# Regrouping the adaLN and sample-attention matmuls into longer bursts, with new yield schedules and earlier weight prefetch

A Trainium2 kernel in Tile, reviewed for correctness before it was run.

## The reference

~~~python
import math
import jax, jax.numpy as jnp
from jax import lax
import numpy as np
D_MODEL = 2048
BATCH = 1
SEQ = 1024
DEPTH = 1
DEC_BATCH = 8
DEC_SEQ = 8
PAST_LEN = 4096
PAGE_SIZE = 128
D_MIX = D_MODEL
HEAD_DIM_A = 64
D_A = (3 * D_MIX) // 8
H_A = D_A // HEAD_DIM_A
D_B = D_MIX // 4
G_B = 4
C_B = D_B // G_B
CHUNK_B = 128
D_C = D_MIX - D_A - D_B
DH_C = 128
H_C = D_C // DH_C
CHUNK_C = 128
CONV_W = 4
PATTERNS = ((128, 1), (512, 4), (2048, 16))
WIN_MAX = 2048
BLK_A = 128
N_BUCKETS = 32
MAX_DIST = 2048
EPS = 1e-6
_SIZES = (D_A, D_A, D_A, D_A, D_B, D_B, D_B, 2 * D_C, D_C, D_C, D_C, H_C, H_C)
D_IN = sum(_SIZES)
SPLIT_IDX = tuple(int(s) for s in np.cumsum(_SIZES)[:-1])
kernel_name = 'hybrid_dilated_gmlp_mlstm_decoder_step'
def _rmsnorm(x, g):
    xf = x.astype(jnp.float32)
    y = xf * lax.rsqrt(jnp.mean(xf * xf, axis=-1, keepdims=True) + EPS)
    return (y * g.astype(jnp.float32)).astype(x.dtype)
def _t5_bucket(dist):
    max_exact = N_BUCKETS // 2
    df = jnp.maximum(dist, 1).astype(jnp.float32)
    large = max_exact + (jnp.log(df / max_exact) / math.log(MAX_DIST / max_exact)
                         * (N_BUCKETS - max_exact)).astype(jnp.int32)
    return jnp.where(dist < max_exact, dist, jnp.minimum(large, N_BUCKETS - 1))
def _combine(outs, lses):
    w = jax.nn.softmax(jnp.stack(lses), axis=0)
    return jnp.einsum('pbsh,pbshd->bshd', w, jnp.stack(outs))
def _dilated_attn_prompt(q, k, v, rel_bias):
    B, S, H, Dh = q.shape
    outs, lses = [], []
    for win, dil in PATTERNS:
        n_back = win // dil
        blk = BLK_A
        nb = -(-S // (dil * blk))
        sp = nb * blk * dil
        padw = ((0, 0), (0, sp - S), (0, 0), (0, 0))
        qs = jnp.pad(q, padw).reshape(B, nb, blk, dil, H, Dh)
        ks = jnp.pad(k, padw).reshape(B, nb, blk, dil, H, Dh)
        vs = jnp.pad(v, padw).reshape(B, nb, blk, dil, H, Dh)
        prev = ((0, 0), (1, 0), (0, 0), (0, 0), (0, 0), (0, 0))
        kk = jnp.concatenate([jnp.pad(ks, prev)[:, :-1], ks], axis=2)
        vv = jnp.concatenate([jnp.pad(vs, prev)[:, :-1], vs], axis=2)
        qi = jnp.arange(blk)[:, None]
        ki = jnp.arange(2 * blk)[None, :]
        j = qi + blk - ki
        band = (j >= 0) & (j <= n_back)
        first = (jnp.arange(nb) == 0)[:, None, None] & (ki < blk)[None]
        mask = band[None] & ~first
        bias = rel_bias[_t5_bucket(jnp.clip(j, 0, n_back) * dil)].astype(jnp.float32).transpose(2, 0, 1)
        s = jnp.einsum('bnqrhd,bnkrhd->bnrhqk', qs, kk).astype(jnp.float32) + bias
        s = jnp.where(mask[None, :, None, None], s, -jnp.inf)
        lse = jax.nn.logsumexp(s, axis=-1)
        p = jnp.exp(s - lse[..., None])
        o = jnp.einsum('bnrhqk,bnkrhd->bnqrhd', p, vv.astype(jnp.float32))
        outs.append(o.reshape(B, sp, H, Dh)[:, :S])
        lses.append(lse.transpose(0, 1, 4, 2, 3).reshape(B, sp, H)[:, :S])
    return _combine(outs, lses)
def _dilated_attn_sample(q, k_all, v_all, rel_bias, n_past):
    T = q.shape[1]
    outs, lses = [], []
    for win, dil in PATTERNS:
        jj = jnp.arange(win // dil + 1)
        idx = n_past + jnp.arange(T)[:, None] - jj[None, :] * dil
        valid = idx >= 0
        idx = jnp.maximum(idx, 0)
        kg = k_all[:, idx]
        vg = v_all[:, idx]
        bias = rel_bias[_t5_bucket(jj * dil)].astype(jnp.float32).T
        s = jnp.einsum('bthd,btjhd->bthj', q, kg).astype(jnp.float32) + bias[None, None]
        s = jnp.where(valid[None, :, None, :], s, -jnp.inf)
        lse = jax.nn.logsumexp(s, axis=-1)
        p = jnp.exp(s - lse[..., None])
        outs.append(jnp.einsum('bthj,btjhd->bthd', p, vg.astype(jnp.float32)))
        lses.append(lse)
    return _combine(outs, lses)
def _sgu(u, vn, w_s, b_s):
    B, S, _ = u.shape
    L = min(CHUNK_B, S)
    nc = S // L
    w = jnp.tril(w_s[:, :L, :L])
    vg = vn.reshape(B, nc, L, G_B, C_B)
    mix = jnp.einsum('gts,bnsgc->bntgc', w, vg) + b_s[:, :L].T[None, None, :, :, None]
    return u * mix.reshape(B, S, D_B).astype(u.dtype)
def _mlstm(q, k, v, i_pre, f_pre, C0, n0, m0):
    B, S, H, D = q.shape
    L = min(CHUNK_C, S)
    nc = S // L
    f32 = jnp.float32
    q = q.astype(f32)
    k = k.astype(f32) * (D ** -0.5)
    v = v.astype(f32)
    ig = i_pre.astype(f32)
    logf = jax.nn.log_sigmoid(f_pre.astype(f32))
    def chunks(a):
        return a.reshape((B, nc, L) + a.shape[2:]).swapaxes(0, 1)
    causal = jnp.tril(jnp.ones((L, L), dtype=bool))
    def step(carry, inp):
        C, n, m = carry
        qc, kc, vc, ic, fc = inp
        bh = jnp.cumsum(fc, axis=1).transpose(0, 2, 1)
        ih = ic.transpose(0, 2, 1)
        dlog = jnp.where(causal, bh[:, :, :, None] - bh[:, :, None, :] + ih[:, :, None, :], -jnp.inf)
        inter = bh + m[:, :, None]
        mt = jnp.maximum(inter, jnp.max(dlog, axis=-1))
        a = jnp.exp(dlog - mt[..., None]) * jnp.einsum('bthd,bshd->bhts', qc, kc)
        w_inter = jnp.exp(inter - mt)
        num = (jnp.einsum('bhts,bshd->bthd', a, vc)
               + w_inter.transpose(0, 2, 1)[..., None] * jnp.einsum('bhkv,bthk->bthv', C, qc))
        den = jnp.sum(a, axis=-1) + w_inter * jnp.einsum('bhk,bthk->bht', n, qc)
        denom = jnp.maximum(jnp.abs(den), jnp.exp(-mt))
        h = num / denom.transpose(0, 2, 1)[..., None]
        bl = bh[:, :, -1]
        g = bl[:, :, None] - bh + ih
        m_new = jnp.maximum(bl + m, jnp.max(g, axis=-1))
        ws = jnp.exp(g - m_new[..., None])
        wc = jnp.exp(bl + m - m_new)
        C_new = wc[..., None, None] * C + jnp.einsum('bhs,bshk,bshv->bhkv', ws, kc, vc)
        n_new = wc[..., None] * n + jnp.einsum('bhs,bshk->bhk', ws, kc)
        return (C_new, n_new, m_new), h
    init = (C0.astype(f32), n0.astype(f32), m0.astype(f32))
    (Cf, nf, mf), hs = lax.scan(step, init, (chunks(q), chunks(k), chunks(v), chunks(ig), chunks(logf)))
    return hs.swapaxes(0, 1).reshape(B, S, H, D), Cf, nf, mf
def _layer(x, c, norm_g, ada_w, ada_b, w_in, qn_g, kn_g, sgu_g, sgu_w, sgu_b, conv_w, conv_b,
           f_bias, i_bias, hn_g, w_out, rel_bias,
           k_buf=None, v_buf=None, conv_buf=None, C0=None, n0=None, m0=None):
    B, S, _ = x.shape
    dt = x.dtype
    f32 = jnp.float32
    mod = jax.nn.silu(c.astype(f32)) @ ada_w.astype(f32) + ada_b.astype(f32)
    shift, scale, gate = jnp.split(mod, 3, axis=-1)
    h = (_rmsnorm(x, norm_g).astype(f32) * (1.0 + scale[:, None]) + shift[:, None]).astype(dt)
    proj = h @ w_in
    (q_a, k_a, v_a, z_a, u_b, v_b, z_b, qk_c, v_c, o_c, z_c, i_c, f_c) = jnp.split(proj, SPLIT_IDX, axis=-1)
    q = _rmsnorm(q_a.reshape(B, S, H_A, HEAD_DIM_A), qn_g) * (HEAD_DIM_A ** -0.5)
    k = _rmsnorm(k_a.reshape(B, S, H_A, HEAD_DIM_A), kn_g)
    v = v_a.reshape(B, S, H_A, HEAD_DIM_A)
    if k_buf is None:
        attn = _dilated_attn_prompt(q, k, v, rel_bias)
        wkeep = min(WIN_MAX, S)
        new_k, new_v = k[:, S - wkeep:], v[:, S - wkeep:]
    else:
        k_all = jnp.concatenate([k_buf.astype(k.dtype), k], axis=1)
        v_all = jnp.concatenate([v_buf.astype(v.dtype), v], axis=1)
        attn = _dilated_attn_sample(q, k_all, v_all, rel_bias, k_buf.shape[1])
        new_k, new_v = k, v
    y_a = attn.reshape(B, S, D_A).astype(dt) * jax.nn.silu(z_a)
    vn = _rmsnorm(v_b, sgu_g)
    y_b = _sgu(u_b, vn, sgu_w, sgu_b) * jax.nn.silu(z_b)
    if conv_buf is None:
        conv_buf = jnp.zeros((B, CONV_W - 1, 2 * D_C), dt)
    xp = jnp.concatenate([conv_buf.astype(qk_c.dtype), qk_c], axis=1)
    qk = conv_b
    for j in range(CONV_W):
        qk = qk + conv_w[j] * xp[:, j:j + S]
    q_c, k_c = jnp.split(jax.nn.silu(qk), 2, axis=-1)
    new_conv = xp[:, -(CONV_W - 1):]
    if C0 is None:
        C0 = jnp.zeros((B, H_C, DH_C, DH_C), f32)
        n0 = jnp.zeros((B, H_C, DH_C), f32)
        m0 = jnp.zeros((B, H_C), f32)
    hc, Cn, nn_, mn = _mlstm(q_c.reshape(B, S, H_C, DH_C), k_c.reshape(B, S, H_C, DH_C),
                             v_c.reshape(B, S, H_C, DH_C), i_c + i_bias, f_c + f_bias, C0, n0, m0)
    hc = _rmsnorm(hc, hn_g.reshape(H_C, DH_C))
    y_c = (hc.reshape(B, S, D_C) * jax.nn.sigmoid(o_c.astype(f32)) * jax.nn.silu(z_c.astype(f32))).astype(dt)
    y = jnp.concatenate([y_a, y_b, y_c], axis=-1) @ w_out
    x = x + (gate[:, None] * y.astype(f32)).astype(dt)
    return x, new_k, new_v, vn, new_conv, Cn, nn_, mn
def setup_inputs(seed: int = 0) -> dict:
    key = jax.random.key(seed)
    ks = jax.random.split(key, 26)
    f32 = jnp.float32
    def nrm(k, shape, s):
        return jax.random.normal(k, shape, f32) * s
    win_buf = min(WIN_MAX, PAST_LEN)
    ada_b = nrm(ks[13], (DEPTH, 3 * D_MODEL), 0.02).at[:, 2 * D_MODEL:].add(1.0)
    return {
        'x_prompt': nrm(ks[0], (BATCH, SEQ, D_MODEL), 1.0),
        'x_sample': nrm(ks[1], (DEC_BATCH, DEC_SEQ, D_MODEL), 1.0),
        'c_prompt': nrm(ks[2], (BATCH, D_MODEL), 1.0),
        'c_sample': nrm(ks[3], (DEC_BATCH, D_MODEL), 1.0),
        'cache_k_win': nrm(ks[4], (DEPTH, DEC_BATCH, win_buf, H_A, HEAD_DIM_A), 1.0),
        'cache_v_win': nrm(ks[5], (DEPTH, DEC_BATCH, win_buf, H_A, HEAD_DIM_A), 1.0),
        'state_conv': nrm(ks[6], (DEPTH, DEC_BATCH, CONV_W - 1, 2 * D_C), 1.0),
        'state_C': nrm(ks[7], (DEPTH, DEC_BATCH, H_C, DH_C, DH_C), 0.1),
        'state_n': nrm(ks[8], (DEPTH, DEC_BATCH, H_C, DH_C), 0.1),
        'state_m': nrm(ks[9], (DEPTH, DEC_BATCH, H_C), 1.0),
        'rel_bias': nrm(ks[10], (N_BUCKETS, H_A), 0.2),
        'norm_g': 1.0 + nrm(ks[11], (DEPTH, D_MODEL), 0.02),
        'ada_w': nrm(ks[12], (DEPTH, D_MODEL, 3 * D_MODEL), 0.1 * D_MODEL ** -0.5),
        'ada_b': ada_b,
        'w_in': nrm(ks[14], (DEPTH, D_MODEL, D_IN), D_MODEL ** -0.5),
        'qn_g': 1.0 + nrm(ks[15], (DEPTH, HEAD_DIM_A), 0.02),
        'kn_g': 1.0 + nrm(ks[16], (DEPTH, HEAD_DIM_A), 0.02),
        'sgu_g': 1.0 + nrm(ks[17], (DEPTH, D_B), 0.02),
        'sgu_w': nrm(ks[18], (DEPTH, G_B, CHUNK_B, CHUNK_B), CHUNK_B ** -0.5),
        'sgu_b': 1.0 + nrm(ks[19], (DEPTH, G_B, CHUNK_B), 0.02),
        'conv_w': nrm(ks[20], (DEPTH, CONV_W, 2 * D_C), CONV_W ** -0.5),
        'conv_b': nrm(ks[21], (DEPTH, 2 * D_C), 0.02),
        'f_bias': 3.0 + 3.0 * jax.random.uniform(ks[22], (DEPTH, H_C), f32),
        'i_bias': nrm(ks[23], (DEPTH, H_C), 0.1),
        'hn_g': 1.0 + nrm(ks[24], (DEPTH, D_C), 0.02),
        'w_out': nrm(ks[25], (DEPTH, D_MIX, D_MODEL), D_MIX ** -0.5),
    }
def reference(x_prompt, x_sample, c_prompt, c_sample, cache_k_win, cache_v_win, state_conv, state_C,
              state_n, state_m, rel_bias, norm_g, ada_w, ada_b, w_in, qn_g, kn_g, sgu_g, sgu_w, sgu_b,
              conv_w, conv_b, f_bias, i_bias, hn_g, w_out):
    xp, xs = x_prompt, x_sample
    p_k, p_v, p_conv, p_C, p_n, p_m = [], [], [], [], [], []
    s_k, s_v, s_sgu, s_conv, s_C, s_n, s_m = [], [], [], [], [], [], []
    for l in range(DEPTH):
        w = (norm_g[l], ada_w[l], ada_b[l], w_in[l], qn_g[l], kn_g[l], sgu_g[l], sgu_w[l], sgu_b[l],
             conv_w[l], conv_b[l], f_bias[l], i_bias[l], hn_g[l], w_out[l], rel_bias)
        xp, nk, nv, _, ncv, nC, nn_, nm = _layer(xp, c_prompt, *w)
        p_k.append(nk); p_v.append(nv); p_conv.append(ncv); p_C.append(nC); p_n.append(nn_); p_m.append(nm)
        xs, nk, nv, nsv, ncv, nC, nn_, nm = _layer(xs, c_sample, *w, cache_k_win[l], cache_v_win[l],
                                                  state_conv[l], state_C[l], state_n[l], state_m[l])
        s_k.append(nk); s_v.append(nv); s_sgu.append(nsv); s_conv.append(ncv)
        s_C.append(nC); s_n.append(nn_); s_m.append(nm)
    return (xp, xs,
            jnp.stack(p_k), jnp.stack(p_v), jnp.stack(p_conv), jnp.stack(p_C), jnp.stack(p_n), jnp.stack(p_m),
            jnp.stack(s_k), jnp.stack(s_v), jnp.stack(s_sgu), jnp.stack(s_conv), jnp.stack(s_C),
            jnp.stack(s_n), jnp.stack(s_m))
_first_inputs = setup_inputs
def setup_inputs(seed=0):
    import zlib
    import numpy as np
    out = dict(_first_inputs(seed))
    spreads = {}
    factors = {'rel_bias': 6.599, 'qn_g': 8.0, 'sgu_g': 2.952, 'sgu_b': 8.0, 'hn_g': 8.0}
    for name, (base, spread) in spreads.items():
        noise = np.random.default_rng([zlib.crc32(name.encode()), seed]).standard_normal(out[name].shape)
        drawn = base * np.exp(spread * noise) if base else spread * noise
        out[name] = __import__('jax').numpy.asarray(drawn.astype(out[name].dtype))
    for name, factor in factors.items():
        out[name] = (out[name] * factor).astype(out[name].dtype)
    return out
_narrow_inputs = setup_inputs
def setup_inputs(seed=0):
    out = dict(_narrow_inputs(seed))
    wider = {'qn_g': 12.0, 'sgu_g': 3.32, 'sgu_b': 4.36, 'hn_g': 6.22}
    for name, times in wider.items():
        mean = out[name].mean()
        out[name] = (mean + times * (out[name] - mean)).astype(out[name].dtype)
    return out
_drawn_inputs = setup_inputs
def setup_inputs(seed=0):
    import zlib
    import numpy as np
    out = dict(_drawn_inputs(seed))
    spreads = {}
    factors = {}
    for name, (base, spread) in spreads.items():
        noise = np.random.default_rng([zlib.crc32(name.encode()), seed]).standard_normal(out[name].shape)
        drawn = base * np.exp(spread * noise) if base else spread * noise
        out[name] = __import__('jax').numpy.asarray(drawn.astype(out[name].dtype))
    for name, factor in factors.items():
        out[name] = (out[name] * factor).astype(out[name].dtype)
    return out
~~~

## The kernel before

This version passed the check below.

Parts that the change does not touch are left out, as marked.

~~~python
import math
from collections import deque
from contextlib import ExitStack
import numpy as np
import concourse.bass as bass
import concourse.tile as tile
from concourse import mybir
FT = mybir.dt.float32
FR = mybir.dt.float32r
I32 = mybir.dt.int32
AF = mybir.ActivationFunctionType
OP = mybir.AluOpType
AX = mybir.AxisListType
D = 2048
NPR = 1024
NB = 8
NT = 8
NSM = NB * NT
TOK = NPR + NSM
CH = ((0, 384), (384, 384), (768, 320))
BLK = ((0, 128, 256), (0, 128, 256), (0, 128, 192))
KT = 16
HA, HC, GB = 12, 6, 4
EPS = 1e-6
NEG = -1.0e30
LB = 1376
CSC = 128 ** -0.5
# ... lines 28 to 39 left out
TILES = _tiles()
_OFF = {}
# ... lines 42 to 46 left out
_FIELDS = (
# ... lines 48 to 51 left out
FO = {}
# ... lines 53 to 56 left out
NCST = _o
class Weights:
# ... lines 59 to 62 left out
    def dma_to(self, j):
        while self.nd <= min(j, len(self.jobs) - 1):
            src, nk = self.jobs[self.nd]
            t = self.pool.tile([128, 512], FT, tag="wraw", name="wraw", bufs=4)
# ... lines 67 to 70 left out
    def split_to(self, j):
        while self.ns <= min(j, len(self.jobs) - 1):
# ... lines 73 to 75 left out
            wh = self.pool.tile([128, 512], FR, tag="wh", name="wh", bufs=4)
            wl = self.pool.tile([128, 512], FR, tag="wl", name="wl", bufs=4)
# ... lines 78 to 88 left out
def body(tc, I, O):
    nc = tc.nc
    V, S, T, G, SP = nc.vector, nc.scalar, nc.tensor, nc.gpsimd, nc.sync
    stack = ExitStack()
    PS = bass.MemoryType.PSUM
    def pool(name, st=None, **kw):
        return (st or stack).enter_context(tc.tile_pool(name=name, **kw))
# ... lines 96 to 103 left out
    def slot(name, dt=FT):
        return up.tile([128, TOK], dt, tag="s", name=name)
    def et(name="e"):
        return ev.tile([128, 388], FT, tag="e", name=name, bufs=7)
    def bank(name="bg"):
        return bgp.tile([128, 512], FT, tag="bg", name=name, bufs=4)
# ... lines 110 to 132 left out
    def age():
        for s in stores:
            s[0] -= 1
        while stores and stores[0][0] <= 0:
            stores.popleft()[1]()
    def drain(q):
# ... lines 139 to 160 left out
    cst = cp.tile([128, NCST], FT, name="cst")
# ... lines 162 to 168 left out
    def rsqrt(out, a, p, shape, tag):
        t = ev.tile([128, 32], FT, tag="rs", name="rs", bufs=2)
# ... lines 171 to 179 left out
    NST = 4
# ... lines 181 to 190 left out
    KA = list(range(10, 16)) + list(range(6, 10))
    KB = list(range(6))
# ... lines 193 to 196 left out
    W = Weights(nc, wp, jobs)
    def products(ps, n, wh, wl, rows, t0, first, last):
        for i, (rh, rl) in enumerate(rows):
            a = slice(i * 128, (i + 1) * 128)
            T.matmul(ps[:, :n], wh[:, a], rh[:, t0:t0 + n], start=first and i == 0, stop=False)
            T.matmul(ps[:, :n], wh[:, a], rl[:, t0:t0 + n], start=False, stop=False)
            T.matmul(ps[:, :n], wl[:, a], rh[:, t0:t0 + n], start=False, stop=last and i == len(rows) - 1)
    ND9 = 9
    gate = cp.tile([128, KT, ND9], FT, name="gate")
    knew = cp.tile([128, 2, 2, NSM], FT, name="knew")
    qg8 = cp.tile([128, 1], FT, name="qg8")
# ... lines 208 to 210 left out
    def big(name, p=128):
        return s0.tile([p, TOK], FT, tag="big", name=name, bufs=5)
# ... lines 213 to 238 left out
    csp = s0.tile([128, KT, 32], FT, name="csp")
# ... lines 240 to 253 left out
    def ada_dma(n):
        while ada_n[0] < min(n, 12 * 8):
            g, i = divmod(ada_n[0], 8)
            if g == 0:
                h, i = divmod(i, 4)
                t = s0.tile([128, 4, 256], FT, tag="ad", name="ad", bufs=4)
                SP.dma_start(t, I["adaw"][0].rearrange("p (k c) -> p k c", k=KT)[:, 4 * i:4 * i + 4, 256 * h:256 * h + 256])
            else:
                t = s0.tile([128, 2, 512], FT, tag="ad", name="ad", bufs=4)
                SP.dma_start(t, I["adaw"][g, :, 1024 * i:1024 * i + 1024].rearrange("p (k c) -> p k c", k=2))
            adr.append(t)
            ada_n[0] += 1
    used = [0]
    def ada_set(ps, s_):
        ada_dma(used[0] + 4)
        for i in range(2):
            t = adr.popleft()
            for r in range(2):
                j = 2 * i + r
                T.matmul(ps[32 * j:32 * j + 32, :], csp[:, 4 * s_ + j, :], t[:, r, :], start=(s_ == 0), stop=(s_ == 3),
                         skip_group_check=True)
        used[0] += 2
    def ada_half(k):
        ps = bank("ad")
        for s_ in range(4):
            ada_dma(used[0] + 4)
            t = adr.popleft()
            for r in range(4):
                T.matmul(ps[32 * r:32 * r + 32, 0:256], csp[:, 4 * s_ + r, :], t[:, r, :], start=(s_ == 0), stop=(s_ == 3),
                         skip_group_check=True)
            used[0] += 1
            if s_ < 3:
                yield
        t = ada_sum(ps, 1)
        yield
        md01.extend(modulation(k, 1, ada_turn(t)))
        yield
    def ada_sum(ps, n=2):
        t = [et("at")[:, :256] for _ in range(n)]
        for i in range(n):
            S.copy(t[i], ps[:, 256 * i:256 * i + 256])
        return t
    def ada_turn(t):
        ps = bank("at")
        n = 2 * len(t)
        for r in range(n):
            T.transpose(ps[:, 128 * r:128 * r + 128], t[r // 2][:, 128 * (r % 2):128 * (r % 2) + 128], ident)
        s = ev.tile([128, 4, ND9], FT, tag="ads", name="ads", bufs=2)
        V.tensor_reduce(s[:, :n], ps[:, :128 * n].rearrange("p (r q x) -> p r x q", r=n, q=4)[:, :, 0:ND9, :], axis=AX.X,
                        op=OP.add)
        return s
    ada_dma(4)
    W.dma_to(1)
    md01 = []
    ps = bank("st")
    for k in range(KT):
        sq = slot("sq")
        if k % 2:
            V.tensor_tensor(sq, xs[k], xs[k], op=OP.mult)
        else:
            S.activation(sq, xs[k], AF.Square)
        token_sums(ps, sq, k == 0, k == KT - 1)
    rbc = s0.tile([128, TOK], FT, tag="big", name="rbc", bufs=5)
    root = token_rsqrt(ps, D, rbc, 1)
    next(root)
    hH, hL = [], []
    def scaled(k, eng):
        eng.tensor_tensor(xs[k], xs[k], rbc, op=OP.mult)
    def modulation(k, nk, ads):
        md = ev.tile([128, 2, 2, ND9], FT, tag="md", name="md", bufs=2)
        a4 = ads.rearrange("p (k s) r -> p k s r", k=2)[:, :nk]
        def row(name, k0):
            return C(name, k0, k0 + nk)[:, :, None].to_broadcast([128, nk, ND9])
        m = md[:, :nk]
        V.tensor_tensor(m[:, :, 0, :], a4[:, :, 0, :], row("adab", k), op=OP.add)
        V.tensor_tensor(m[:, :, 1, :], a4[:, :, 1, :], row("adab", KT + k), op=OP.add)
        V.scalar_tensor_tensor(m[:, :, 1, :], m[:, :, 1, :], 1.0, row("ng", k), op0=OP.add, op1=OP.mult)
        return [md[:, i] for i in range(nk)]
    def modulate(k, md, t0=0, t1=TOK):
        x = xs[k]
        if t0 == 0:
            hH.append(slot("hH", FR))
        a = slice(t0, min(t1, NPR))
        V.tensor_scalar(x[:, a], x[:, a], md[:, 1, 0:1], md[:, 0, 0:1], op0=OP.mult, op1=OP.add)
        if t1 == TOK:
            x3 = x[:, NPR:].rearrange("p (b t) -> p b t", b=NB)
            V.tensor_tensor(x3, x3, md[:, 1, 1:9][:, :, None].to_broadcast([128, NB, NT]), op=OP.mult)
            V.tensor_tensor(x3, x3, md[:, 0, 1:9][:, :, None].to_broadcast([128, NB, NT]), op=OP.add)
        S.copy(hH[k][:, t0:t1], x[:, t0:t1])
    def modulate_low(k, t0=0, t1=TOK, eng=V):
        if t0 == 0:
            hL.append(slot("hL", FR))
        eng.tensor_tensor(hL[k][:, t0:t1], xs[k][:, t0:t1], hH[k][:, t0:t1].bitcast(FT), op=OP.subtract)
    def ada_group(g):
        ps = bank("ad")
        for s_ in range(4):
            ada_set(ps, s_)
            if s_ < 3:
                yield
        t = ada_sum(ps)
        yield
        ads = ada_turn(t)
        if g == 1:
            md01.extend(modulation(2, 2, ads))
        elif g < 8:
            md = modulation(2 * g, 2, ads)
            for k in range(2):
                modulate(2 * g + k, md[k])
                yield
            modulate_low(2 * g)
            yield
            modulate_low(2 * g + 1)
        else:
            k = 4 * (g - 8)
            for r in range(4):
                V.tensor_scalar(gate[:, k + r, :], ads[:, r, :],
                                C("adab", 2 * KT + k + r, 2 * KT + k + r + 1), None, op0=OP.add)
        yield
    def bias_vectors():
        parts = ((gt("oc"), 0, TOK), (gp.tile([128, LB - TOK], FT, name="oc2"), TOK, LB))
        for t, a, b in parts:
            SP.dma_start(t[0:32, :b - a], I["onehot"][:, a:b])
            SP.dma_start(t[64:64 + HA, :b - a], I["cadd"][:, a:b])
        for _ in range(12):
            yield
        while hp:
            yield
        for t, a, b in parts:
            for o in range(0, b - a, 512):
                n = min(512, b - a - o)
                ps = bank("bv")
                T.matmul(ps[:HA, :n], C("rel", rows=32), t[0:32, o:o + n], start=True, stop=True)
                v = t[64:64 + HA, o:o + n]
                V.tensor_tensor(v, ps[:HA, :n], v, op=OP.add)
                yield
            later(lambda t=t, a=a, b=b: SP.dma_start(bvec[:, a:b], t[64:64 + HA, :b - a]))
        for _ in range(6):
            yield
        SP.dma_start(skew[:, 0:8], bvec[:, None, :].to_broadcast([HA, 8, LB]))
        for h in range(HA):
            for _ in range(4):
                yield
            SP.dma_start(skew[h, 8:128], bvec[h:h + 1].to_broadcast([120, LB]))
        yield
    def big(name, p=128):
        return s0.tile([p, TOK], FT, tag="big", name=name, bufs=5)
    ifw = []
    def gate_weights():
        raw = s0.tile([128, 1024], FT, tag="ad", name="ifr", bufs=4)
        SP.dma_start(raw[:, :512], I["wif"])
        w = s0.tile([128, KT, 2, 32], FR, tag="ad", name="ifw", bufs=4)
        r3 = raw[:, :512].rearrange("p (k c) -> p k c", k=KT)
        S.copy(w[:, :, 0, :], r3)
        V.tensor_tensor(w[:, :, 1, :], r3, w[:, :, 0, :].bitcast(FT), op=OP.subtract)
        ifw.append(w)
    accs = [big(f"acc{j}") for j in range(NST)]
    groups = [ada_group(g) for g in range(8)]
    halves = [ada_half(k) for k in range(2)]
    for _ in range(2):
        next(halves[0])
        next(root)
    for _ in root:
        pass
    W.split_to(1)
    for k in range(2):
        scaled(k, V)
    for k in range(2, 6):
        scaled(k, G)
    for _ in range(2):
        next(halves[0])
    for _ in range(2):
        next(halves[1])
    next(halves[0])
    next(halves[1])
    w0 = [W.get(False), W.get(False)]
    def high(ks, c):
        t0, n = CH[c]
        for k in ks:
            modulate(k, md01[k], t0, t0 + n)
    def low(ks, c):
        t0, n = CH[c]
        for k in ks:
            modulate_low(k, t0, t0 + n, G if k else V)
    for c in range(3):
        high((0,), c)
        low((0,), c)
    for k in range(2):
        for c, (t0, n) in enumerate(CH):
            for j in range(NST):
                ps = mm.tile([128, 512], FT, tag="mm", name="mm")
                wh, wl = w0[j // 2]
                o = 256 * (j % 2) + 128 * k
                products(ps, n, wh[:, o:], wl[:, o:], [(hH[k], hL[k])], t0, True, True)
                a = accs[j][:, t0:t0 + n]
                if k == 0:
                    S.copy(a, ps[:, :n])
                else:
                    V.tensor_tensor(a, a, ps[:, :n], op=OP.add)
                u = NST * c + j
                if k == 0 and u in (0, 2):
                    next(halves[1])
                if k == 0 and u in (4, 6, 8):
                    high((1,), (u - 4) // 2)
                if k == 0 and u in (6, 8, 10):
                    low((1,), (u - 6) // 2)
                if (k, u) in ((0, 1), (0, 5), (0, 9), (1, 1), (1, 3)):
                    next(groups[1])
                if k == 1 and u in (4, 6, 8):
                    high((2, 3), (u - 4) // 2)
                if k == 1 and u in (6, 8, 10):
                    low((2, 3), (u - 6) // 2)
                if (k, u) in ((0, 10), (1, 5)):
                    W.split_to(2 + k)
        if k == 0:
            W.dma_to(5)
    AT = [{0: (1,), 3: (1,), 5: (1,), 6: (1,), 7: (1, 2), 8: (1,), 10: (2,)} for _ in range(8)]
    AT[1] = {0: (1,), 2: (1,), 3: (1,), 5: (1,), 6: (1,), 7: (1,), 8: (1,), 9: (1, 2), 11: (2,)}
    AT[6] = {0: (1,), 2: (1,), 4: (1,), 5: (1,), 7: (1,), 8: (1,)}
    for g in range(1, 8):
        u = 0
        for jj in range(2):
            wh, wl = W.get()
            for jt in range(2):
                j = 2 * jj + jt
                a = slice(256 * jt, 256 * jt + 256)
                for c, (t0, n) in enumerate(CH):
                    ps = mm.tile([128, 512], FT, tag="mm", name="mm")
                    products(ps, n, wh[:, a], wl[:, a], [(hH[k], hL[k]) for k in (2 * g, 2 * g + 1)], t0, True, True)
                    V.tensor_tensor(accs[j][:, t0:t0 + n], accs[j][:, t0:t0 + n], ps[:, :n], op=OP.add)
                    for d in AT[g].get(u, ()):
                        if g + d < 8:
                            next(groups[g + d])
                    if u in (1, 4) and 2 * g + 4 + u // 4 < KT:
                        scaled(2 * g + 4 + u // 4, G)
                    if g == 6 and u == 11:
                        gate_weights()
                    age()
                    u += 1
                if g == 7:
                    later(lambda j=j: SP.dma_start(vbD[j], accs[j]), 2)
    def ada_gates():
        for g in range(8, 12):
            yield from ada_group(g)
    def column(j, handler, during=None):
        ps = [None] * 3
        for q in range(4):
            wh, wl = W.get()
            for c, (t0, n) in enumerate(CH):
                if q == 0:
                    ps[c] = mm.tile([128, 512], FT, tag="mm", name="mm")
                products(ps[c], n, wh, wl, [(hH[k], hL[k]) for k in range(4 * q, 4 * q + 4)], t0, q == 0, q == 3)
                if q == 3:
                    handler(c, ps[c], t0, n)
                tick()
            if during is not None:
                during(q)
    col = {x: i for i, x in enumerate(TILES)}
    nat = cp.tile([128, 9, 4, HC], FT, name="nat")
    wcb = cp.tile([128, HC, 16], FT, name="wcb")
    s_m = cp.tile([HC, NB], FT, name="smt")
    p_m = cp.tile([HC, 1], FT, name="pmt")
    ift = []
    def gate_column():
        ift.append(big("ift"))
        R, w = ift[0], ifw[0]
        for c, (t0, n) in enumerate(CH):
            ps = mm.tile([128, 512], FT, tag="mm", name="mm")
            for k in range(KT):
                T.matmul(ps[0:64, :n], w[:, k].rearrange("p s c -> p (s c)"), hH[k][:, t0:t0 + n], start=(k == 0),
                         stop=False, skip_group_check=True)
                T.matmul(ps[0:32, :n], w[:, k, 0, :], hL[k][:, t0:t0 + n], start=False, stop=(k == KT - 1),
                         skip_group_check=True)
            S.copy(R[0:64, t0:t0 + n], ps[0:64, :n])
    def gates_prep():
        R = ift[0]
        for c, (t0, n) in enumerate(CH):
            ps = bank("if")
            T.matmul(ps[:38, :n], C("gif", rows=64), R[0:64, t0:t0 + n], start=True, stop=True)
            S.copy(R[:38, t0:t0 + n], ps[:38, :n])
            yield
        ig, lf, t2, bh = (big(x, HC) for x in ("ig", "lf", "t2", "bh"))
        mt = slot("mt")[:HC]
        m9 = s0.tile([HC, 3, NB, 9], FT, name="m9")
        mp = s0.tile([HC, 3, 16], FT, name="mp")
        S.activation(ig, R[0:HC, :], AF.Identity, bias=C("ifb", rows=HC))
        S.activation(lf, R[32:32 + HC, :], AF.Identity, bias=C("ifb", rows=HC, r0=32))
        S.activation(t2, lf, AF.Abs)
        S.activation(t2, t2, AF.Exp, scale=-1.0)
        V.tensor_scalar(t2, t2, 1.0, None, op0=OP.add)
        S.activation(t2, t2, AF.Ln)
        yield
# ... lines 545 to 635 left out
    sel = pool("qk", bgs, bufs=1).tile([96, 3, 128], FR, name="sel")
# ... lines 637 to 642 left out
    def rms(cc, g, emit):
# ... lines 644 to 660 left out
        yh, yc = (ev.tile([128, 388], FR, tag="e", name=x, bufs=7)[:96, :384] for x in ("yh", "yc"))
# ... lines 662 to 703 left out
    cw = mp_.tile([128, 12, 4], FT, name="cw")
    cb = mp_.tile([128, 12], FT, name="cb")
    V.tensor_scalar(cw, C("convw").rearrange("p (a b) -> p a b", a=12), 0.5, None, op0=OP.mult)
    V.tensor_scalar(cb, C("convb"), 0.5, None, op0=OP.mult)
    hg4 = mp_.tile([128, HC], FT, name="hg4")
    V.tensor_scalar(hg4, C("hng"), 0.25, None, op0=OP.mult)
    sconv = mp_.tile([128, 12, NB, 3], FT, name="sconv")
    SP.dma_start(sconv, I["sconv"])
    pcv = mp_.tile([128, 12, 3], FT, name="pcv")
    pnt = mp_.tile([128, HC], FT, name="pnt")
    snt = mp_.tile([128, HC, NB], FT, name="snt")
    mt_ = {}
    def mtile(name, bufs):
        return mp_.tile([128, TOK], FT, tag=name, name=name, bufs=bufs)
# ... lines 718 to 739 left out
    def h_qk(h, isk):
        m = h + HC * isk
        keep = {}
        def f(c, ps, t0, n):
# ... lines 744 to 747 left out
            R = et("R")
# ... lines 749 to 754 left out
            if c == 2:
                Rs = ev.tile([128, NB, 11], FT, tag="Rs", name="Rs", bufs=1)
# ... lines 757 to 773 left out
    def small(name, shape, bufs=2):
        return mp_.tile(shape, FT, tag=name, name=name, bufs=bufs)
    def mlstm(h):
# ... lines 777 to 782 left out
        for i in range(2):
            c0.append(mp_.tile([128, 4, 129], FT, tag="c0", name="c0", bufs=2))
# ... lines 785 to 804 left out
        def second(c, p, b1):
            E = small("E", [128, 128])
# ... lines 807 to 865 left out
        kv = ev.tile([128, 388], FR, tag="e", name="kvp", bufs=7)
# ... lines 867 to 881 left out
        for i in range(2):
            c = c0[i][:, :, 0:128]
            G.tensor_tensor(c, c, wcs[:, 4 * i:4 * i + 4][:, :, None].to_broadcast([128, 4, 128]), op=OP.mult)
            vm = mp_.tile([128, 4, 128], FR, tag="vm", name="vm", bufs=1)
# ... lines 886 to 947 left out
    wT = gp.tile([128, GB, 128], FT, name="wT")
    wTs = gp.tile([NSM, GB, NSM], FT, name="wTs")
    bbc = gp.tile([128, GB, 128], FT, name="bbc")
# ... lines 951 to 954 left out
    def gt(name):
        return gp.tile([128, TOK], FT, tag="g", name=name, bufs=7)
    def sgu():
# ... lines 958 to 978 left out
        for g in range(GB):
            vn = gt("vnat")
            vs = gp.tile([NSM, 128], FT, tag="vs", name="vs", bufs=2)
# ... lines 982 to 1002 left out
            T.matmul(ps[:, 0:NSM], vs, wTs[:, g, :], start=True, stop=True)
            V.tensor_tensor(m[:, NPR:].rearrange("p (b t) -> p b t", b=NB),
                            ps[:, 0:NSM].rearrange("p (b t) -> p b t", b=NB),
                            bbc[:, g, None, 0:NT].to_broadcast([128, NB, NT]), op=OP.add)
            ms[g] = m
            yield
    def h_ub(g):
        def f(c, ps, t0, n):
            while g not in ms:
                step(lp)
            m = ms[g][:, t0:t0 + n]
            V.scalar_tensor_tensor(m, ps[:, :n], 0.5, m, op0=OP.mult, op1=OP.mult)
        return f
    def h_zb(g):
        def f(c, ps, t0, n):
            m = ms[g][:, t0:t0 + n]
            t = et("tz")
            S.activation(t[:, :n], ps[:, :n], AF.Tanh, scale=0.5)
            V.scalar_tensor_tensor(t[:, :n], t[:, :n], 1.0, ps[:, :n], op0=OP.add, op1=OP.mult)
            G.tensor_tensor(m, m, t[:, :n], op=OP.mult)
            if c == 2:
                later(lambda: SP.dma_start(yD[6 + g], ms.pop(g)))
        return f
    qst = slot("qst")[:, :1024].rearrange("p (q i b x) -> p q i b x", q=2, i=2, b=NB)
    G.memset(qst, 0.0)
    qst_.append(qst)
    lp.append(sgu())
    lp.append(bias_vectors())
    for x in (("ka", 1), ("qa", 0), ("qa", 1)):
        column(col[x], h_qka(x[1], x[0] == "ka"))
    for g in range(GB):
        column(col["ub", g], h_ub(g))
        column(col["zb", g], h_zb(g))
    drain(lp)
    flush()
    st2.close()
    st3 = ExitStack()
    ap_ = pool("samp", st3, bufs=1)
    SW = 1288
    kv = [(x, qd, hf, i) for qd in range(3) for hf in range(2) for x in ("ck", "cv") for i in range(5)]
    kvq, kvn = deque(), [0, 0]
    def kv_dma(n):
        while kvn[0] < min(n, len(kv)):
            x, qd, hf, i = kv[kvn[0]]
            t = ap_.tile([128, 4, 512], FT, tag="k", name="kv", bufs=3)
            SP.dma_start(t, I[x][qd, hf, i].rearrange("p (b c) -> p b c", b=4))
            kvq.append(t)
            kvn[0] += 1
    def kv_get():
        kvn[1] += 1
        kv_dma(kvn[1] + 2)
        return kvq.popleft()
    def sample(qd):
        while hp:
            yield
        bt = ap_.tile([128, SW], FT, tag="bt", name="bt", bufs=1)
        bA = ap_.tile([128, 96], FT, tag="bA", name="bA", bufs=1)
        vn = ap_.tile([NSM, 256], FT, tag="vn", name="vn", bufs=1)
        hs = 128 * LB
        for b in range(4):
            a = slice(32 * b, 32 * b + 32)
            SP.dma_start(bt[a, 768:1280], dap(skew, 4 * qd * hs + 511, [[hs, 4], [LB - 1, 8], [1, 512]]))
            SP.dma_start(bA[a, :], dap(skew, 4 * qd * hs + 1280, [[hs, 4], [0, 8], [1, 96]]))
            SP.dma_start(bt[a, 1280:], dap(skew, 4 * qd * hs + 1023, [[hs, 4], [LB - 1, 8], [1, 8]]))
        SP.dma_start(vn, O["s_v"][:, 256 * qd:256 * qd + 256])
        kv_dma(20 * qd + 3)
        for _ in range(4 if qd else 8):
            yield
        V.tensor_tensor(bt[:, 0:768].rearrange("p (a c) -> p a c", c=8), bA[:, :, None].to_broadcast([128, 96, 8]),
                        C("mA")[:, None, :].to_broadcast([128, 96, 8]), op=OP.add)
        for hf in range(2):
            sm = ap_.tile([128, SW], FT, tag="sm", name="sm", bufs=1)
            mx = ap_.tile([128, 6], FT, tag="mx", name="mx", bufs=2)
            for i in range(5):
                k = kv_get()
                if i % 2 == 0:
                    ps = bank("sq")
                o = 256 * (i % 2)
                for x in range(2):
                    for b in range(4):
                        T.matmul(ps[32 * b:32 * b + 32, o:o + 256], qst[:, qd % 2, x, 4 * hf + b, :],
                                 k[:, b, 256 * x:256 * x + 256], start=(x == 0), stop=(x == 1), skip_group_check=True)
                w = 512
                if i == 4:
                    w = 264
                    for x in range(2):
                        for b in range(4):
                            t = NT * (4 * hf + b)
                            T.matmul(ps[32 * b:32 * b + 32, 256:264], qst[:, qd % 2, x, 4 * hf + b, :],
                                     knew[:, qd % 2, x, t:t + NT], start=(x == 0), stop=(x == 1), skip_group_check=True)
                if i % 2 or i == 4:
                    j = i // 2
                    V.tensor_tensor_reduce(sm[:, 512 * j:512 * j + w], ps[:, :w], bt[:, 512 * j:512 * j + w], 1.0,
                                           mx[:, j - 1:j] if j else -3.0e38, op0=OP.add, op1=OP.max,
                                           accum_out=mx[:, j:j + 1])
                yield
            V.tensor_scalar(mx[:, 3:4], mx[:, 2:3], -1.0, None, op0=OP.mult)
            S.activation(sm, sm, AF.Exp, bias=mx[:, 3:4], accum_out=mx[:, 4:5])
            V.reciprocal(mx[:, 5:6], mx[:, 4:5])
            V.tensor_scalar(sm, sm, mx[:, 5:6], None, op0=OP.mult)
            s64 = ap_.tile([128, NSM], FT, tag="s64", name="s64", bufs=1)
            V.tensor_tensor(s64.rearrange("p (b t) -> p b t", b=NB), sm[:, None, 1280:].to_broadcast([128, NB, NT]),
                            C("mN", 8 * hf, 8 * hf + 8)[:, :, None].to_broadcast([128, NB, NT]), op=OP.mult)
            yield
            yield
            def turn(j):
                ps = bank("sT")
                pt = ap_.tile([128, 256], FT, tag="pt", name="pt", bufs=3)
                if j == 5:
                    T.transpose(ps[:NSM, 0:128], s64, ident)
                    S.copy(pt[:NSM, :128], ps[:NSM, :128])
                else:
                    for x in range(2):
                        T.transpose(ps[:, 128 * x:128 * x + 128], sm[:, 256 * j + 128 * x:256 * j + 128 * x + 128],
                                    ident)
                    S.copy(pt, ps[:, :256])
                return pt
            os_ = bank("os")
            pts = [turn(0)]
            yield
            pts.append(turn(1))
            yield
            for i in range(5):
                v = kv_get()
                for x in range(2):
                    for b in range(4):
                        T.matmul(os_[32 * b:32 * b + 32, :256], pts[i][:, 128 * x + 32 * b:128 * x + 32 * b + 32],
                                 v[:, b, 256 * x:256 * x + 256], start=(i == 0 and x == 0), stop=False,
                                 skip_group_check=True)
                if i < 4:
                    pts.append(turn(i + 2))
                yield
            for b in range(4):
                T.matmul(os_[32 * b:32 * b + 32, :256], pts[5][:NSM, 32 * b:32 * b + 32], vn, start=False, stop=True,
                         skip_group_check=True)
            ost = ap_.tile([128, 256], FT, tag="pt", name="ost", bufs=3)
            S.copy(ost, os_[:, :256])
            yield
            ps = bank("ot")
            for i in range(2):
                T.transpose(ps[:, 128 * i:128 * i + 128], ost[:, 128 * i:128 * i + 128], ident)
            ob = ap_.tile([128, 2, 4, NT], FT, tag="ob", name="ob", bufs=1)
            for i in range(2):
                o4 = ps[:, 128 * i:128 * i + 128].rearrange("p (b h t) -> p b h t", b=4, h=4)
                for h in range(2):
                    a = slice(64 * h, 64 * h + 64)
                    V.tensor_copy(ob[a, i], o4[a, :, 2 * i + h, :])
            later(lambda ob=ob, hf=hf: SP.dma_start(
                yD[2 * qd:2 * qd + 2, :, NPR + 32 * hf:NPR + 32 * hf + 32].rearrange("i p x -> p i x"),
                ob.rearrange("p i b t -> p i (b t)")), 2)
            yield
    def h_za(p):
        def f(c, ps, t0, n):
            t = et("tz")
            S.activation(t[:, :n], ps[:, :n], AF.Tanh, scale=0.5)
            V.scalar_tensor_tensor(t[:, :n], t[:, :n], 1.0, ps[:, :n], op0=OP.add, op1=OP.mult)
            later(lambda: SP.dma_start(zD[p, :, t0:t0 + n], t[:, :n]), 1)
        return f
    state["rate"] = 0.85
    for qd in range(2):
        lp.append(sample(qd))
        for x in (("ka", 2 * qd + 2), ("ka", 2 * qd + 3), ("qa", 2 * qd + 2), ("qa", 2 * qd + 3)):
            column(col[x], h_qka(x[1], x[0] == "ka"))
    state["rate"] = 0.75
    lp.append(sample(2))
    yH, yL = {}, {}
    raws, zs = {}, {}
    def fetch_y(k):
        raws[k] = slot("yraw")
        SP.dma_start(raws[k], yD[k])
        if k < 6:
            zs[k] = tp.tile([128, NSM], FT, tag="zs", name="zs", bufs=2)
            SP.dma_start(zs[k], zD[k, :, NPR:])
    def load_y(k, eng=V):
        raw = raws.pop(k)
        if k < 6:
            V.scalar_tensor_tensor(raw[:, NPR:], raw[:, NPR:], 0.5, zs.pop(k), op0=OP.mult, op1=OP.mult)
        yH[k], yL[k] = slot("yH", FR), slot("yL", FR)
        S.copy(yH[k], raw)
        eng.tensor_tensor(yL[k], raw, yH[k].bitcast(FT), op=OP.subtract)
    def swap(q):
        if q < 3:
            for k in KA[(0, 0, 3)[q]:(0, 3, 7)[q]]:
                load_y(k)
            for k in KA[(0, 3, 7)[q]:(3, 7, 10)[q]]:
                fetch_y(k)
    def swap_last():
        for k in KA[7:]:
            yield
            load_y(k)
    for p in range(6):
        if p == 5:
            drain(lp)
        column(col["za", p], h_za(p), swap if p == 5 else None)
    drain(hp)
    flush()
    st3.close()
    bgs.close()
    ph1.close()
    st4 = ExitStack()
    aps = pool("aps", st4, bufs=1, space=PS)
    mm = pool("mm2", st4, bufs=3, space=PS)
    tp = pool("att", st4, bufs=1)
    NKB = NPR // 128
    def prep(hd):
        E = G if hd else V
        p, i = divmod(hd, 2)
        e = {"p": p, "i": i}
        kr = slot("kr")
        for s_ in range(2):
            SP.dma_start(kr[64 * s_:64 * s_ + 64, :NPR], O["p_k"][64 * hd:64 * hd + 64, :])
        qr = slot("qr")
        for s_ in range(2):
            SP.dma_start(qr[64 * s_:64 * s_ + 64, :NPR], qD[p, 64 * i:64 * i + 64, :])
        e["bt"] = tp.tile([128, 1152], FT, tag="bt", name="btab", bufs=2)
        SP.dma_start(e["bt"], dap(skew, hd * 128 * LB + 127, [[LB - 1, 128], [1, 1152]]))
# ... lines 1219 to 1246 left out
    def scores(e, m):
        P = []
        for r in range(2):
# ... lines 1250 to 1252 left out
            s = tp.tile([128, 256 * (m + 1)], FT, tag=f"P{m}", name="P", bufs=2)
            mx = tp.tile([128, 6], FT, tag="mx", name="mx", bufs=6)
            np_ = 0
            for k0 in range(0, nk, 512):
                w = min(512, nk - k0)
                wide = max(w, 256)
                ps = aps.tile([128, 512], FT, tag="a", name="s", bufs=5)
# ... lines 1260 to 1279 left out
            P.append(s)
            if r or m:
                yield
        return P
    def turn(e, m, P, po, j):
        pt = aps.tile([128, 512], FT, tag="a", name="pt", bufs=5)
        pH = tp.tile([128, 512], FR, tag="pH", name="pH", bufs=3)
        pL = tp.tile([128, 512], FR, tag="pL", name="pL", bufs=3)
# ... lines 1288 to 1300 left out
    def values(e, m, po, j, pH, pL):
# ... lines 1302 to 1308 left out
        if j == m:
            t = tp.tile([64, 256], FT, tag="t", name="t", bufs=2)
# ... lines 1311 to 1317 left out
    def all_scores(e):
        for hd in range(HA):
            pg = prep(hd + 1) if hd + 1 < HA else loads(KB[:3])
            nxt = None
            for m in range(4):
                g = scores(e, m)
                while True:
                    try:
                        next(g)
                    except StopIteration as x:
                        P = x.value
                        break
                    yield
                    if pg is not None and m and clk[0] % 2:
                        try:
                            next(pg)
# ... lines 1334 to 1344 left out
    def attention():
# ... lines 1346 to 1349 left out
        while scoring is not None or tq or vq or due:
            if vq and vq[0][0] <= clk[0]:
                e, m, po, j, pH, pL = vq.popleft()[1]
                if j == 0:
                    po.append(aps.tile([128, 512], FT, tag="a", name="o", bufs=5))
                values(e, m, po, j, pH, pL)
            if scoring is not None:
                try:
                    next(scoring)
                except StopIteration:
                    scoring = None
            if tq and tq[0][0] <= clk[0]:
                a = tq.popleft()[1]
                vq.append((clk[0] + 2, a[:2] + a[3:] + turn(*a)))
            todo = sorted((x for x in due if x[0] <= clk[0]), key=lambda x: x[1])
            due[:] = [x for x in due if x[0] > clk[0]]
# ... lines 1366 to 1378 left out
    CO = ((0, 512), (512, 320), (832, 256))
    def residual(x, c, ps, t0, n, dm):
# ... lines 1381 to 1383 left out
        if c == 2:
            u = tp.tile([128, NB, NT], FT, tag="u", name="u", bufs=1)
# ... lines 1386 to 1389 left out
    def project(pieces, src, dst):
        for dm in range(KT):
            x = tp.tile([128, TOK], FT, tag="x", name="xo", bufs=2)
            SP.dma_start(x, src[dm])
            ps = [None] * 3
            for q, (k0, nk) in enumerate(pieces):
                wh, wl = W.get()
                last = q == len(pieces) - 1
                for c, (t0, n) in enumerate(CO):
                    if q == 0:
                        ps[c] = mm.tile([128, 512], FT, tag="mm", name="mm")
                    for r in range(nk):
                        products(ps[c], n, wh[:, 128 * r:], wl[:, 128 * r:], [(yH[k0 + r], yL[k0 + r])],
                                 t0, q == 0 and r == 0, last and r == nk - 1)
                        if last and r == nk - 1:
                            residual(x, c, ps[c], t0, n, dm)
                            if dst is not oD and dm == KT - 1:
                                SP.dma_start(dst[dm, :, t0:t0 + n], x[:, t0:t0 + n])
                        tick()
            if dst is oD or dm < KT - 1:
                later(lambda dm=dm, x=x: SP.dma_start(dst[dm], x), 2)
    hp.append(swap_last())
# ... lines 1412 to 1420 left out
_INS = ("x_prompt x_sample c_prompt c_sample cache_k_win cache_v_win state_conv state_C state_n state_m rel_bias "
# ... lines 1422 to 1460 left out
def kernel(**inputs):
# ... lines 1462 to 1538 left out
    ins = {k: nc.dram_tensor("in_" + k, a.shape, mybir.dt.from_np(a.dtype), kind="ExternalInput").ap()
           for k, a in arrays.items()}
    ous = {k: nc.dram_tensor("out_" + k, s, FT, kind="ExternalOutput").ap() for k, s in outs.items()}
# ... lines 1542 to 1565 left out
~~~

## The change

The small 32-column matmuls of the adaLN projection and of the decode-step attention are issued in longer runs, so that TensorE switches less often between them and the full-width projection matmuls. Outside group 1, `ada_group` now does two `ada_set` calls per step, and it prefetches its next weight pieces before each yield between sets and before `ada_sum`. The `AT` tables are redrawn for the smaller number of steps. In `sample`, two key or value pieces are processed per step, and extra yields keep the overall pace.

~~~diff
--- before.py
+++ after.py
@@ -347,10 +347,14 @@
     def ada_group(g):
         ps = bank("ad")
         for s_ in range(4):
             ada_set(ps, s_)
-            if s_ < 3:
+            if s_ < 3 and (g == 1 or s_ % 2):
+                ada_dma(used[0] + 4)
                 yield
+                if g >= 8:
+                    yield
+        ada_dma(used[0] + 4)
         t = ada_sum(ps)
         yield
         ads = ada_turn(t)
         if g == 1:
@@ -465,11 +469,11 @@
                 if (k, u) in ((0, 10), (1, 5)):
                     W.split_to(2 + k)
         if k == 0:
             W.dma_to(5)
-    AT = [{0: (1,), 3: (1,), 5: (1,), 6: (1,), 7: (1, 2), 8: (1,), 10: (2,)} for _ in range(8)]
-    AT[1] = {0: (1,), 2: (1,), 3: (1,), 5: (1,), 6: (1,), 7: (1,), 8: (1,), 9: (1, 2), 11: (2,)}
-    AT[6] = {0: (1,), 2: (1,), 4: (1,), 5: (1,), 7: (1,), 8: (1,)}
+    AT = [{2: (1,), 4: (1,), 5: (1,), 6: (1,), 7: (1,), 8: (2,)} for _ in range(8)]
+    AT[1] = {1: (1,), 4: (1,), 6: (1,), 7: (1,), 8: (1,), 9: (1,), 10: (2,)}
+    AT[6] = {1: (1,), 4: (1,), 5: (1,), 7: (1,), 8: (1,)}
     for g in range(1, 8):
         u = 0
         for jj in range(2):
             wh, wl = W.get()
@@ -1072,8 +1076,9 @@
                         C("mA")[:, None, :].to_broadcast([128, 96, 8]), op=OP.add)
         for hf in range(2):
             sm = ap_.tile([128, SW], FT, tag="sm", name="sm", bufs=1)
             mx = ap_.tile([128, 6], FT, tag="mx", name="mx", bufs=2)
+            yield
             for i in range(5):
                 k = kv_get()
                 if i % 2 == 0:
                     ps = bank("sq")
@@ -1094,9 +1099,10 @@
                     j = i // 2
                     V.tensor_tensor_reduce(sm[:, 512 * j:512 * j + w], ps[:, :w], bt[:, 512 * j:512 * j + w], 1.0,
                                            mx[:, j - 1:j] if j else -3.0e38, op0=OP.add, op1=OP.max,
                                            accum_out=mx[:, j:j + 1])
-                yield
+                    yield
+                    yield
             V.tensor_scalar(mx[:, 3:4], mx[:, 2:3], -1.0, None, op0=OP.mult)
             S.activation(sm, sm, AF.Exp, bias=mx[:, 3:4], accum_out=mx[:, 4:5])
             V.reciprocal(mx[:, 5:6], mx[:, 4:5])
             V.tensor_scalar(sm, sm, mx[:, 5:6], None, op0=OP.mult)
@@ -1117,22 +1123,22 @@
                                     ident)
                     S.copy(pt, ps[:, :256])
                 return pt
             os_ = bank("os")
-            pts = [turn(0)]
-            yield
-            pts.append(turn(1))
+            pts = [turn(0), turn(1)]
+            yield
             yield
             for i in range(5):
                 v = kv_get()
                 for x in range(2):
                     for b in range(4):
                         T.matmul(os_[32 * b:32 * b + 32, :256], pts[i][:, 128 * x + 32 * b:128 * x + 32 * b + 32],
                                  v[:, b, 256 * x:256 * x + 256], start=(i == 0 and x == 0), stop=False,
                                  skip_group_check=True)
-                if i < 4:
-                    pts.append(turn(i + 2))
-                yield
+                if i % 2:
+                    pts += [turn(i + 1), turn(i + 2)]
+                    yield
+                    yield
             for b in range(4):
                 T.matmul(os_[32 * b:32 * b + 32, :256], pts[5][:NSM, 32 * b:32 * b + 32], vn, start=False, stop=True,
                          skip_group_check=True)
             ost = ap_.tile([128, 256], FT, tag="pt", name="ost", bufs=3)
~~~

## The check

The check is the build for the chip, then a run in the instruction-level simulator with its race detector on. The run must end, and the outputs must be finite and agree with the reference within bounds. The ways it can end:

A. it passes
B. a data race: two accesses to the same memory (SBUF, PSUM or DRAM) that nothing orders, a PSUM bank conflict among them
C. a semaphore race: a wait that different increments can meet, or an increment or clear that is not ordered with a wait and can change what the wait sees
D. deadlock or hang: instructions wait on each other for ever, whether the build finds the cycle, the simulator stops, or the run times out
E. NaN or inf turns up in an output or on the way
F. wrong values: finite, but they differ from the reference by more than the check allows
G. a read of memory that was never written or still holds another tile's data, or an access out of bounds
H. the build refuses the kernel: no space, an operand or instruction that the hardware rules do not allow, or a check of the builder such as low-precision accumulation
I. the chip stops the program with an error

## The review, before the run

**Step counts of `ada_group`.** Group 1 still yields five times, matching its five `next(groups[1])` calls. Groups 2 to 7 now yield six times: after set 1, after `ada_sum`, after each of two `modulate` calls, after the first `modulate_low`, and at the end. `AT[1]` gives group 2 six steps. Every later group gets one `d=2` step and five `d=1` steps. All of `hH` and `hL` for a group therefore exists before its products. The order of `hH.append` and `hL.append` is kept. `scaled` still precedes `modulate` by a whole group. Safe.

**Piece order in `adr`.** Group g+1 takes its first pieces only after group g has popped all eight. Safe.

**Slots of tag "ad" (4).** The two halves use 8 pieces and groups 1 to 7 use 56, so `used[0]` reaches 64.
- Before, the last prefetch of group 7 was at the head of set 3, `ada_dma(62 + 4)`. Pieces 64 and 65 were held and two slots were free. `gate_weights` at `g == 6 and u == 11` takes exactly two tiles of this tag, `ifr` and `ifw`.
- Now group 7's second step, at g=6, u=1, ends with the new `ada_dma(used[0] + 4)`, which is `ada_dma(68)`. Pieces 64 to 67 fill all four slots. Their only readers are the matmuls of `ada_group(8)`, inside `ada_gates`.

So `ifr` cannot be written until group 8's first `ada_set` has read piece 64, and `ifw` also needs a free slot. `gate_column` multiplies by `ifw[0]`. Slots go out in first-write order, so `ifr` cannot overtake the prefetched pieces.

Whether this closes into a cycle depends on driver lines that are not shown. The main loop never steps `ada_gates`, and the gate weights are loaded one group before the loop ends, so `gate_column` most likely comes first. `gates_prep` then opens `bank("if")`, and that matmul reads `R` from `gate_column`. If this precedes group 8's `bank("ad")`, the shared tag "bg" must serve it first. The cycle is then: group 8's bank waits for "if", "if" waits for `gate_column`, `gate_column` waits for `ifw`, and `ifw` waits for group 8's matmul. If `ada_gates` opens its bank first, its matmuls may be hoisted and the build succeeds.

**PSUM in `ada_set` and `sample`.** The order of start and stop per 32-partition quadrant is unchanged. In `sample`, the second half-bank's `start` clears written-bits after the first half has finished accumulating. By the Trainium skill's "PSUM — Partial Sum Buffer", the clear leaves data intact. Safe.

**`turn` indices.** Turns 0 and 1 come first, 2 and 3 after i=1, 4 and 5 after i=3. `pts[i]` always exists, and `pts[5]` exists before the new-token matmul. Tag "pt" has 3 slots: piece 3 replaces piece 0, which i=0 has already read, and `ost` replaces piece 3. Safe.

**kv ring (3).** `kv_get` prefetches by count and does not depend on yields. The order ck then cv is unchanged. Safe.

**Pacing of `sample`.** Each half now yields 17 times against 16. Sample 0 needs 42 steps, against about 0.85 × 48 = 41 in the next four columns. Its last read of `qst` and `knew` is near step 31, before the pair-4 and pair-5 columns overwrite index 0. The later `drain(lp)` absorbs the overrun. Safe on the visible rates.

**Numerics, layouts, dtypes.** The arithmetic and operand shapes are untouched. The `sm` columns are covered by j=0, 1, 2 (512 + 512 + 264 = 1288).

**Least trusted place.** The trailing `ada_dma(used[0] + 4)` for g=7, because `gate_weights` shares that ring.

Chances: A 38, B 2, C 1, D 52, E 1, F 3, G 1, H 2, I 0.
Forecast: D.

## The result

The version deadlocked.

~~~text
DeadlockException: Deadlock detected!
Tile ifr_1623 (needed by I-1624, InstDMACopy from kernel.py::407) is waiting for a slot of tag 'ad' of pool 'start' (bufs=4); all of that tag's slots are held by ad_1496, ad_1498, ad_1504, ad_1506.
Tile mm_1666 (needed by I-1667, InstMatmult from kernel.py::201) is waiting for a slot of tag 'mm' (without tag= or offset=, a tile's tag is its name) of pool 'mm' (bufs=4); all of that tag's slots are held by mm_1634, mm_1642, mm_1650, mm_1658.
If the tiles on a line above must be live at the same time, raise bufs= for their tag or give some of them another tag.
  line 1548, in kernel: with tile.TileContext(nc) as tc:
~~~

## The repair

A later version passed the same check. Against the failing version:

~~~diff
--- before.py
+++ after.py
@@ -343,23 +343,23 @@
     def modulate_low(k, t0=0, t1=TOK, eng=V):
         if t0 == 0:
             hL.append(slot("hL", FR))
         eng.tensor_tensor(hL[k][:, t0:t1], xs[k][:, t0:t1], hH[k][:, t0:t1].bitcast(FT), op=OP.subtract)
     def ada_group(g):
         ps = bank("ad")
         for s_ in range(4):
             ada_set(ps, s_)
             if s_ < 3 and (g == 1 or s_ % 2):
-                ada_dma(used[0] + 4)
+                ada_dma(min(used[0] + 4, 66 if g < 8 else 96))
                 yield
                 if g >= 8:
                     yield
-        ada_dma(used[0] + 4)
+        ada_dma(min(used[0] + 4, 66 if g < 8 else 96))
         t = ada_sum(ps)
         yield
         ads = ada_turn(t)
         if g == 1:
             md01.extend(modulation(2, 2, ads))
         elif g < 8:
             md = modulation(2 * g, 2, ads)
             for k in range(2):
                 modulate(2 * g + k, md[k])
~~~

## Which parts matter

Each of these was run through the same check:

- only the part of the repair at lines 352 to 352 (from `ada_dma(used[0] + 4)`) of the failing version: deadlocked, as before
- only the part of the repair at lines 356 to 356 (from `ada_dma(used[0] + 4)`) of the failing version: passed the check

## Why

**The cause.** The trailing `ada_dma(used[0] + 4)` in `ada_group`, just before `t = ada_sum(ps)`, takes two more slots of tag "ad" than the next user of that tag can spare.

**The arithmetic.** The halves consume pieces 0 to 7, and group g consumes pieces 8g to 8g+7. `AT[5]` steps group 7 once at u=8 (sets 0 and 1). `AT[6]` steps it again at u=1 (sets 2 and 3).
- At the head of set 3, `used[0]` is 62. `ada_dma(66)` loads pieces 64 and 65, as the earlier version did.
- After set 3, `used[0]` is 64. The new trailing call is `ada_dma(68)` and loads pieces 66 and 67.

All four slots now hold pieces that only group 8 reads. The tile numbers fit this. Tiles and instructions share one counter ("ifr_1623 (needed by I-1624"). Between ad_1498 and ad_1504 there is room for one DMA and the four matmuls of one `ada_set`.

**The order in code.** The holders are written at g=6, u=1. The waiter `ifr` is written in `gate_weights()` at g=6, u=11. The matmuls that would release the holders belong to `ada_gates`, which is defined after the loop and which `AT` never steps. They therefore stand later in the code than `ifr`. So `ifr` waits for reads that come after it.

**The second line of the message.** kernel.py::201 is the first matmul of `products`. The holders mm_1634, mm_1642, mm_1650 and mm_1658 are eight numbers apart. That is one trip of the accumulation loop: a tile, six matmuls and one add. They are numbered after `ifr`. Their slots are freed by VectorE adds that stand, in code order, behind the VectorE subtract of `gate_weights`, which needs `ifw` and so `ifr`. TensorE stops at the fifth such tile, ahead of any group 8 matmul in code order. If each engine keeps that order, this closes the circle:
- `ifr` waits for group 8's matmuls.
- Those stand behind the stalled products.
- The products wait for adds that stand behind `gate_weights`.

No data dependency between `gate_weights` and those adds is visible, so that link rests on engine order, and so does the link from the stalled products to group 8's matmuls. The message does not print that order. Part of `Weights` is also left out, so the exact edge is not settled.

**The repair.** The cap 66 at the trailing call leaves pieces 64 and 65 in the ring and two slots free, one each for `ifr` and `ifw`. That is the same state as in the version that passed. It cures the cycle, because `ifr` no longer needs anything that comes later. The run with only this line passed.

The same cap at the call inside the loop changes nothing:
- Below group 8 its largest argument is 64 (group 7 after set 1, `used[0]` 60), so 66 never binds.
- From group 8 on, 96 is the bound that `min(n, 12 * 8)` already applies.

The run with only that line deadlocked as before. For the same reason the `96` branch of the trailing call has no effect.

The redrawn `AT` tables, the paired steps of `ada_group` and the regrouping in `sample` remain in the version that passed, so they are not faults by themselves. Skipping the trailing call for group 7 should do the same as the cap; this was not run.

## On a chip

The build refuses the kernel, so no program reaches a chip. If the same waits were built as they stand, the engines would wait for ever: the Trainium skill's "Debugging Trainium Hangs" lists an unsatisfiable set of dependencies among the causes of a hang. That case was not run.

## The review in hindsight

The forecast was right, and the step that decided it was the slot count: `used[0]` at 64, `ada_dma(68)`, "Pieces 64 to 67 fill all four slots", set against the two tiles that `gate_weights` takes. The least trusted place it named is the very line whose repair alone passed.

One flaw is real. The review wrote "Whether this closes into a cycle depends on driver lines that are not shown" and built its cycle through the "bg" banks and `gate_column`. The message names neither. The stall is already in the printed accumulation loop, in the "mm" ring. The printed lines offered that route. `gate_weights` ends in a `V.tensor_tensor`, the adds of g=7 follow on the same engine, and "mm" has at most four slots (PSUM has eight banks and "bg" takes four), so, if each engine keeps code order, TensorE stalls before any step of `ada_gates`. Following VectorE past `gate_weights` could have justified more than 52 for D.

## What to carry to other kernels

When a prefetch is moved earlier or added at the end of a trip, evaluate it at the last trip with real numbers: which tiles does it leave in the ring, and where in the code are they next read? If another tile of the same tag is first written before those reads, and the reads stand behind work that waits for that tile, give the ring room for both, cap the prefetch, or give one of them another tag. Then follow the blocked tile's consumers on each engine, because the stall can reach other rings, as it did here with "mm".
